# A change to a kernel

A Trainium2 kernel in Tile for eight cores. Each change is traced through the code before it is run; then its result is given, and at the end why.

## The inputs

From the reference program:

~~~python
D_MODEL = 1024
BATCH = 1
SEQ = 1024
DEPTH = 1
D_MIX = D_MODEL
GLA_HEADS = 4
GLA_DV = D_MIX // 2 // GLA_HEADS
GLA_DK = GLA_DV // 2
GLA_RANK = 16
GLA_GATE_TAU = 16.0
GLA_CHUNK = 64
SWA_HEADS = 8
SWA_KV_HEADS = 2
SWA_HEAD_DIM = D_MIX // 2 // SWA_HEADS
SWA_WINDOW = 128
N_EXPERTS = 32
TOP_K = 4
D_FF = D_MODEL
SWIGLU_LIMIT = 7.0
SWIGLU_ALPHA = 1.702
MOE_BLOCK = 128
NORM_EPS = 1e-5
SPLIT_SIZES = (
    GLA_HEADS * GLA_DK,
    GLA_HEADS * GLA_DK,
    GLA_HEADS * GLA_DV,
    GLA_HEADS * GLA_DV,
    GLA_RANK,
    SWA_HEADS * SWA_HEAD_DIM,
    SWA_KV_HEADS * SWA_HEAD_DIM,
    SWA_KV_HEADS * SWA_HEAD_DIM,
)
D_IN = sum(SPLIT_SIZES)
D_CAT = GLA_HEADS * GLA_DV + SWA_HEADS * SWA_HEAD_DIM
kernel_name = "hymba_gla_swa_sink_moe"
_drawn_inputs = setup_float32
def setup_float32(seed: int = 0) -> dict:
    key = jax.random.key(0)
    ks = jax.random.split(key, 20)
    f32 = jnp.float32
    def nrm(k, shape, scale):
        return jax.random.normal(k, shape, f32) * scale
    Ly = DEPTH
    return {
        "x": nrm(ks[0], (BATCH, SEQ, D_MODEL), 1.0),
        "norm1_g": 1.0 + nrm(ks[1], (Ly, D_MODEL), 0.02),
        "w_in": nrm(ks[2], (Ly, D_MODEL, D_IN), D_MODEL ** -0.5),
        "w_alpha_up": nrm(ks[3], (Ly, GLA_RANK, GLA_HEADS * GLA_DK), GLA_RANK ** -0.5),
        "b_alpha": nrm(ks[4], (Ly, GLA_HEADS * GLA_DK), 0.1) + 2.0,
        "gla_norm_g": 1.0 + nrm(ks[5], (Ly, GLA_DV), 0.02),
        "swa_sinks": nrm(ks[6], (Ly, SWA_HEADS), 0.5),
        "swa_norm_g": 1.0 + nrm(ks[7], (Ly, SWA_HEAD_DIM), 0.02),
        "w_out": nrm(ks[8], (Ly, D_CAT, D_MODEL), D_CAT ** -0.5),
        "norm2_g": 1.0 + nrm(ks[9], (Ly, D_MODEL), 0.02),
        "w_router": nrm(ks[10], (Ly, D_MODEL, N_EXPERTS), D_MODEL ** -0.5),
        "b_router": nrm(ks[11], (Ly, N_EXPERTS), 0.01),
        "w_glu": nrm(ks[12], (Ly, N_EXPERTS, D_MODEL, D_FF), D_MODEL ** -0.5),
        "b_glu": nrm(ks[13], (Ly, N_EXPERTS, D_FF), 0.01),
        "w_lin": nrm(ks[14], (Ly, N_EXPERTS, D_MODEL, D_FF), D_MODEL ** -0.5),
        "b_lin": nrm(ks[15], (Ly, N_EXPERTS, D_FF), 0.01),
        "w_down": nrm(ks[16], (Ly, N_EXPERTS, D_FF, D_MODEL), D_FF ** -0.5),
        "b_down": nrm(ks[17], (Ly, N_EXPERTS, D_MODEL), 0.01),
        "final_g": 1.0 + nrm(ks[18], (D_MODEL,), 0.02),
    }
def setup_float32(seed=0):
    import zlib
    import numpy as np
    out = dict(_drawn_inputs(seed))
    spreads = {}
    factors = {'swa_sinks': 8.0, 'b_glu': 8.0, 'b_lin': 22.288, 'b_down': 8.0, 'final_g': 8.439}
    for name, (base, spread) in spreads.items():
        noise = np.random.default_rng([zlib.crc32(name.encode()), seed]).standard_normal(out[name].shape)
        drawn = base * np.exp(spread * noise) if base else spread * noise
        out[name] = __import__('jax').numpy.asarray(drawn.astype(out[name].dtype))
    for name, factor in factors.items():
        out[name] = (out[name] * factor).astype(out[name].dtype)
    return out
def setup_inputs():
    return {k: jnp.asarray(v).astype(jnp.bfloat16) for k, v in setup_float32(0).items()}
~~~

## The kernel

This version passes the check below. Parts that the changes do not touch are left out, as marked.

~~~python
import contextlib
import numpy as np
from concourse import mybir
import concourse.bass as bass
from concourse.libnrt import PhysicalAddress, get_dma_mask_from_physical, logical_to_physical_core_id
BF = mybir.dt.bfloat16
F32 = mybir.dt.float32
FH = mybir.dt.float16
I32 = mybir.dt.int32
AF = mybir.ActivationFunctionType
OP = mybir.AluOpType
AX = mybir.AxisListType
GROUPS = [list(range(8))]
CAP = 256
WA, WB = 112, 56
EPS = 1e-5
BIG = 1e30
def input_shard_spec():
    return {}
def _core_table():
    t = np.zeros((8, 128, 16), np.float32)
    for r in range(8):
        for j in range(8):
            t[r, :, j] = 1.0 if j < r else 0.0
        t[r, :, 8] = BIG if r == 0 else 0.0
        t[r, :, 9] = float(r)
    return t
def kernel(tc, ins, outs):
    nc = tc.nc
    out = outs[0]
    PE, ACT, DVE, POOL, SP = nc.tensor, nc.scalar, nc.vector, nc.gpsimd, nc.sync
    core_d = nc.inline_tensor(_core_table(), name="coretab")
    hn_all = nc.dram_tensor("hn_all", [128, 8, 1024], FH)
    mst = [nc.dram_tensor(f"mst{i}", [8 * w, 2], F32) for i, w in enumerate((WA, WB))]
    y3 = nc.dram_tensor("y3", [8 * WB, 512], BF)
    pid = nc.partition_id()
    x = ins["x"]
    with contextlib.ExitStack() as st_:
# ... lines 39 to 43 left out
        def P(shape, dt, name):
            return sb0.tile(shape, dt, name=name)
        def T(shape, dt, name):
            return sb.tile(shape, dt, name=name)
        def PS(shape, dt=F32, name="ps"):
            return pp.tile(shape, dt, name=name, tag="ps")
        def after(i, j):
            tc.add_manual_dep(i.ins, j.ins.name, mybir.DependencyInfo(mybir.DependencyClass.Sync, mybir.DependencyReason.DATA))
        def order(i, j):
            tc.add_manual_dep(i.ins, j.ins.name, mybir.DependencyInfo(mybir.DependencyClass.NoSync, mybir.DependencyReason.DATA))
        def W(name):
            return wp.tile([128, 8, 1024], BF, name=name, tag="we", bufs=7)
# ... lines 56 to 61 left out
        wA, wS, wVR, wo = W("wA"), W("wS"), W("wVR"), W("wo")
# ... lines 63 to 83 left out
        sinks = T([128, 8], BF, "sinks")
# ... lines 85 to 102 left out
        ORDER = [(k, e) for e in range(4) for k in "gld"]
        def load_w(*idx, gates={}):
            todo = []
            for i in idx:
                kind, e = ORDER[i]
                t = wt[kind, e] = W(f"we{i}")
                src = ins[{"g": "w_glu", "l": "w_lin", "d": "w_down"}[kind]][0, bass.ds(pid * 4 + e, 1)].rearrange("o (c p) f -> (o p) c f", p=128)
                todo += [(q // 8, i, q % 8, t, src) for q in range(16)]
            for n, (h, i, k, t, src) in enumerate(sorted(todo, key=lambda v: v[:3])):
                d = SP.dma_start(out=t[:, k, h * 512:(h + 1) * 512], in_=src[:, k, h * 512:(h + 1) * 512])
                if n in gates:
                    after(d, gates[n])
# ... lines 115 to 128 left out
        ident, tri, ones = (P([128, 128], BF, n) for n in ("ident", "tri", "ones"))
        cmask = T([128, 128], BF, "cmask")
        idh = P([128, 128], FH, "idh")
        DVE.tensor_scalar(out=idh[:], in0=ij[:, 0:128], scalar1=0.0, scalar2=None, op0=OP.is_equal)
        DVE.tensor_scalar(out=ident[:], in0=ij[:, 0:128], scalar1=0.0, scalar2=None, op0=OP.is_equal)
        ident, idh, tri, ones, cmask = ident[:], idh[:], tri[:], ones[:], cmask[:]
        nhalf = P([128, 8], F32, "nhalf")
        DVE.memset(nhalf[:], -0.5)
        junk = P([128, 1024], BF, "junk")
        junk2 = T([128, 1024], BF, "junk2")
        def rms_rstd(ss, n, name, w=1):
            ms = P([128, w], F32, name + "_ms")
            DVE.tensor_scalar(out=ms[:], in0=ss, scalar1=1.0 / n, scalar2=EPS, op0=OP.mult, op1=OP.add)
            r = P([128, w], F32, name + "_r")
            POOL.tensor_tensor(out=r[:], in0=ms[:], in1=nhalf[:, 0:w], op=OP.pow)
            return r
# ... lines 145 to 147 left out
        DVE.scalar_tensor_tensor(out=junk2[:, 0:512], in0=xo[:, 512:1024], scalar=1.0, in1=xo[:, 512:1024], op0=OP.mult, op1=OP.mult,
                                 accum_out=ssx[:, 1:2])
        DVE.tensor_tensor(out=ssx[:, 0:1], in0=ssx[:, 0:1], in1=ssx[:, 1:2], op=OP.add)
        rx = rms_rstd(ssx[:, 0:1], 1024, "n1a")
        u = sb.tile([128, 1024], FH, name="u", tag="u", bufs=1)
        DVE.tensor_scalar(out=u[:, 0:512], in0=xo[:, 0:512], scalar1=rx[:], scalar2=None, op0=OP.mult)
        ACT.activation(u[:, 512:1024], xo[:, 512:1024], AF.Copy, scale=rx[:])
        vec = P([128, 128], F32, "vec")
# ... lines 156 to 158 left out
        def u_transposes(u, w, mid=None):
            tp = [PS([128, 4, 128], FH) for _ in range(2)]
            for k in range(8):
                PE.transpose(tp[k // 4][:, k % 4, :], u[:, k * 128:(k + 1) * 128], idh)
            if mid is not None:
                mid()
            DVE.tensor_tensor(out=uT[:, 0:4, w * 128:(w + 1) * 128], in0=tp[0][:],
                              in1=n1[:, 0:4, None].to_broadcast([128, 4, 128]), op=OP.mult)
            for k in range(4, 8):
                ACT.activation(uT[:, k, w * 128:(w + 1) * 128], tp[1][:, k - 4, :], AF.Copy, scale=n1[:, k:k + 1])
        def vectors():
            vps = PS([128, 10], BF)
            PE.transpose(vps[:], vrow[:], ident[0:10, 0:10])
            DVE.tensor_copy(vec[:, 66:76], vps[:])
        u_transposes(u, 1, vectors)
        uo = lambda k: uT[:, k, 128:256]
# ... lines 175 to 181 left out
        for hp in range(2):
# ... lines 183 to 185 left out
        for hp in range(2):
            PE.matmul(gps[:, hp, :], wau[:, hp * 128:(hp + 1) * 128], zT[:], start=True, stop=True)
        nba = T([128, 2], F32, "nba")
        DVE.tensor_scalar(out=nba[:], in0=vec[:, 74:76], scalar1=-1.0, scalar2=None, op0=OP.mult)
        spl = T([128, 2, 128], F32, "spl")
        for hp in range(2):
            ACT.activation(spl[:, hp, :], gps[:, hp, :], AF.Softplus, bias=nba[:, hp:hp + 1], scale=-1.0)
        ACT.activation(warm2[:], spl[:, 1, 0:1], AF.Exp)
        rst = T([128, 2, 2, 64], F32, "rst")
        DVE.memset(rst[:], 1.0)
        DVE.memset(rst[:, :, :, 0:1], 0.0)
        qpad = T([128, 4, 128], BF, "qpad")
        qin = T([128, 4, 128], BF, "qin")
        sq = T([128, 8, 128], FH, "sq")
        bcs = T([128, 2, 2, 64], F32, "bcs")
        f4 = lambda t: t.rearrange("p a b c -> p (a b c)")
        DVE.tensor_tensor_scan(out=f4(bcs[:]), data0=f4(rst[:]), data1=spl[:].rearrange("p a b -> p (a b)"), initial=0.0,
                               op0=OP.mult, op1=OP.add)
        eb = T([128, 2, 2, 64], F32, "eb")
        enb = T([128, 2, 2, 64], F32, "enb")
        ACT.activation(enb[:], bcs[:], AF.Exp, scale=1.0 / 16)
        eb_i = ACT.activation(eb[:], bcs[:], AF.Exp, scale=-1.0 / 16)
        sx = T([128, 2, 132], BF, "sx")
        Dc = T([128, 2, 1], F32, "Dc")
        for hp in range(2):
            for k in range(8):
                PE.matmul(qps[:, hp, :], wA[:, k, hp * 128:hp * 128 + 128], uo(k), start=k == 0, stop=k == 7)
        vps2 = PS([128, 512])
        for k in range(8):
            PE.matmul(vps2[:], uo(k), wVR[:, k, 0:512], start=k == 0, stop=k == 7)
        keT = T([128, 2, 128], BF, "keT")
        DVE.tensor_tensor(out=keT[:], in0=kps[:], in1=enb[:].rearrange("p a b c -> p a (b c)"), op=OP.mult)
        va = T([128, 512], FH, "va")
        DVE.tensor_copy(va[:], vps2[:])
        DVE.tensor_tensor(out=Dc[:], in0=eb[:, :, 0, 63:64], in1=eb[:, :, 1, 63:64], op=OP.mult)
        ktl = T([128, 2, 128], FH, "ktl")
        for hp in range(2):
            DVE.tensor_scalar(out=ktl[:, hp, 0:64], in0=keT[:, hp, 0:64], scalar1=Dc[:, hp, :], scalar2=None, op0=OP.mult)
            DVE.tensor_scalar(out=ktl[:, hp, 64:128], in0=keT[:, hp, 64:128], scalar1=eb[:, hp, 1, 63:64], scalar2=None, op0=OP.mult)
        ktp = PS([128, 2, 128], FH)
        for hp in range(2):
            PE.transpose(ktp[:, hp, :], ktl[:, hp, :], idh)
        ktn = T([128, 2, 128], FH, "ktn")
        DVE.tensor_copy(ktn[:], ktp[:])
        sps = PS([128, 2, 256])
        for hp in range(2):
            PE.matmul(sps[:, hp, :], ktn[:, hp, :], va[:, hp * 256:(hp + 1) * 256], start=True, stop=True)
        DVE.tensor_copy(sx[:, :, 128:129], Dc[:])
        DVE.tensor_tensor(out=sx[:, :, 129:130], in0=Dc[:], in1=sx[:, :, 128:129], op=OP.subtract)
        DVE.memset(sx[:, :, 130:132], 0.0)
        DVE.tensor_copy(sx[0:64, :, 0:128], sps[0:64, :, 0:128])
        ACT.activation(sx[64:128, :, 0:128], sps[64:128, :, 128:256], AF.Copy)
        sall = T([128, 8, 264], BF, "sall")
        with tc.collective(replica_groups=GROUPS, shared_outs=[sall[:]], sems=1, stream="st") as cc:
            (recv,) = cc.sems
            sxf = sx[:].rearrange("p a b -> p (a b)")
            cc.remote_dma_broadcast_einops(sall[:], sxf, remote_sem=recv, repeat="R p f -> S p R f")
            cc.wait_inc(recv, 16, acquire=[sall[:]])
        DVE.memset(qpad[:], 0.0)
        DVE.memset(qin[:], 0.0)
        DVE.memset(sq[:], 0.0)
        for hp in range(2):
            for hf in range(2):
                p0 = hf * 64
                DVE.scalar_tensor_tensor(out=qpad[p0:p0 + 64, 2 * hp + hf, :], in0=qps[p0:p0 + 64, hp, :], scalar=0.125,
                                         in1=eb[p0:p0 + 64, hp].rearrange("p a b -> p (a b)"), op0=OP.mult, op1=OP.mult)
        for hp in range(2):
            q2 = slice(2 * hp, 2 * hp + 2)
            DVE.tensor_copy(qin[:, q2, 0:64], qpad[:, q2, 0:64])
            DVE.tensor_scalar(out=qin[:, q2, 64:128], in0=qpad[:, q2, 64:128], scalar1=eb[:, hp, 0, 63:64], scalar2=None, op0=OP.mult)
        ssp = T([128, 2], F32, "ssp")
        up = sb.tile([128, 1024], FH, name="up", tag="u", bufs=1)
        after(ACT.activation(junk[:], xp[:], AF.Square, accum_out=ssp[:, 0:1]), eb_i)
        rp_ = rms_rstd(ssp[:, 0:1], 1024, "n1b")
        DVE.tensor_scalar(out=up[:], in0=xp[:], scalar1=rp_[:], scalar2=None, op0=OP.mult)
        for j in range(4):
# ... lines 262 to 268 left out
        DVE.tensor_scalar(out=cmask, in0=ij[:, 0:128], scalar1=0.0, scalar2=None, op0=OP.is_ge)
# ... lines 270 to 273 left out
        At = T([128, 4, 128], FH, "At")
        DVE.tensor_tensor(out=At[:], in0=aps_[:], in1=cmask[:, None, :].to_broadcast([128, 4, 128]), op=OP.mult)
# ... lines 276 to 278 left out
        kT = T([128, 256], FH, "kT")
        ACT.activation(kT[:], kp[:], AF.Copy)
        rel = T([128, 256], F32, "rel")
        DVE.tensor_scalar(out=rel[:], in0=ij[:], scalar1=-1.0, scalar2=128.0, op0=OP.mult, op1=OP.add)
        m1 = T([128, 256], F32, "m1")
        DVE.tensor_scalar(out=m1[:], in0=rel[:], scalar1=0.0, scalar2=BIG, op0=OP.is_lt, op1=OP.mult)
        DVE.tensor_tensor(out=m1[:], in0=m1[:], in1=rel[:], op=OP.add)
        DVE.tensor_scalar(out=rel[:], in0=rel[:], scalar1=127.5, scalar2=BIG, op0=OP.is_gt, op1=OP.mult)
        relb = T([128, 256], BF, "relb")
        DVE.tensor_tensor(out=relb[:], in0=m1[:], in1=rel[:], op=OP.add)
        DVE.tensor_scalar(out=relb[:, 0:128], in0=relb[:, 0:128], scalar1=core[:, 8:9], scalar2=None, op0=OP.add)
        bias = T([128, 8, 256], BF, "bias")
        for h in range(8):
            DVE.tensor_scalar(out=bias[:, h, :], in0=relb[:], scalar1=-(2.0 ** -(h + 1)), scalar2=None, op0=OP.mult)
        vp = PS([128, 2, 128])
        for w in range(2):
            for k in range(8):
                PE.matmul(vp[:, w, :], uT[:, k, w * 128:(w + 1) * 128], wS[:, k, 640:768], start=k == 0, stop=k == 7)
        vb = T([128, 2, 128], FH, "vb")
        ACT.activation(vb[:], vp[:], AF.Copy)
        vps = PS([128, 74], BF)
        PE.transpose(vps[:], vrb[:], ident[0:74, 0:74])
        DVE.tensor_copy(vec[:, 0:66], vps[:, 0:66])
        n2c = P([128, 8], F32, "n2c")
        DVE.tensor_copy(n2c[:], vps[:, 66:74])
        mx = T([128, 8], F32, "mx")
        nm = T([128, 8], F32, "nm")
        den = T([128, 8], F32, "den")
        es = T([128, 8], F32, "es")
        pr = T([128, 8, 256], FH, "pr")
        def softmax(b):
            b2 = slice(2 * b, 2 * b + 2)
            sp_ = PS([128, 2, 256])
            for i in range(2):
                h = 2 * b + i
                PE.matmul(sp_[:, i, :], sq[:, h, :], kT[:], start=True, stop=False)
                PE.matmul(sp_[:, i, :], ident, bias[:, h, :], start=False, stop=True)
            ri = DVE.tensor_reduce(out=mx[:, b2], in_=sp_[:], axis=AX.X, op=OP.max)
            if b == 2:
                after(ri, sfx_i)
            DVE.tensor_tensor(out=mx[:, b2], in0=mx[:, b2], in1=sinks[:, b2], op=OP.max)
            DVE.tensor_scalar(out=nm[:, b2], in0=mx[:, b2], scalar1=-1.0, scalar2=None, op0=OP.mult)
            for i in range(2):
                h = 2 * b + i
                ACT.activation(pr[:, h, :], sp_[:, i, :], AF.Exp, bias=nm[:, h:h + 1], accum_out=den[:, h:h + 1])
        softmax(0)
        softmax(1)
        sal = sall[:].rearrange("p r (a b) -> p r a b", a=2)
        dm = T([128, 8, 2], F32, "dm")
        mk = core[:, 0:8][:, :, None].to_broadcast([128, 8, 2])
        DVE.tensor_tensor(out=dm[:], in0=sal[:, :, :, 128], in1=sal[:, :, :, 129], op=OP.add)
        DVE.scalar_tensor_tensor(out=dm[:], in0=dm[:], scalar=-1.0, in1=mk, op0=OP.add, op1=OP.mult)
        DVE.tensor_scalar(out=dm[:], in0=dm[:], scalar1=1.0, scalar2=None, op0=OP.add)
        sfx = T([128, 8, 2], F32, "sfx")
        DVE.memset(sfx[:], 1.0)
        for j in range(5, -1, -1):
            DVE.tensor_tensor(out=sfx[:, j, :], in0=sfx[:, j + 1, :], in1=dm[:, j + 1, :], op=OP.mult)
        sfx_i = DVE.tensor_tensor(out=sfx[:], in0=sfx[:], in1=mk, op=OP.mult)
        softmax(2)
        softmax(3)
        DVE.tensor_tensor(out=es[:], in0=sinks[:], in1=mx[:], op=OP.subtract)
        ACT.activation(es[:], es[:], AF.Exp)
        rp = PS([128, 512])
        for k in range(8):
            PE.matmul(rp[:], uo(k), wVR[:, k, 512:1024], start=k == 0, stop=k == 7)
        sg = T([128, 512], F32, "sg")
        ACT.activation(sg[:], rp[:], AF.Tanh, scale=0.5)
        dg = T([128, 7, 2, 128], FH, "dg")
        for hp in range(2):
            for j in range(7):
                di = (POOL if j in (2, 5) else DVE).tensor_scalar(out=dg[:, j, hp, :], in0=idh, scalar1=sfx[:, j, hp:hp + 1], scalar2=None, op0=OP.mult)
        sip = PS([128, 2, 128])
        for hp in range(2):
            for j in range(7):
                PE.matmul(sip[:, hp, :], dg[:, j, hp, :], sal[:, j, hp, 0:128], start=j == 0, stop=j == 6)
        Sb = T([128, 2, 128], BF, "Sb")
        DVE.tensor_copy(Sb[:], sip[:])
        si_ = DVE.tensor_scalar(out=sg[:], in0=sg[:], scalar1=0.5, scalar2=0.5, op0=OP.mult, op1=OP.add)
        after(si_, di)
        DVE.tensor_tensor(out=sg[:], in0=sg[:], in1=rp[:], op=OP.mult)
        oa = PS([128, 4, 128])
        for h in range(4):
            PE.matmul(oa[:, h, :], At[:, h, :], va[:, h * 128:(h + 1) * 128], start=True, stop=False)
            PE.matmul(oa[:, h, :], qin[:, h, :], Sb[:, h // 2, :], start=False, stop=True)
        cat = T([128, 1024], FH, "cat")
        cT = T([128, 8, 128], FH, "cT")
        ssa = T([128, 4], F32, "ssa")
        for h in range(4):
            ACT.activation((junk2 if h % 2 else junk)[:, h * 128:(h + 1) * 128], oa[:, h, :], AF.Square, accum_out=ssa[:, h:h + 1])
        ra = rms_rstd(ssa[:], 128, "na", 4)
        cpg = PS([128, 4, 128], FH)
        for h in range(4):
            DVE.scalar_tensor_tensor(out=cat[:, h * 128:(h + 1) * 128], in0=oa[:, h, :], scalar=ra[:, h:h + 1],
                                     in1=sg[:, h * 128:(h + 1) * 128], op0=OP.mult, op1=OP.mult)
            PE.transpose(cpg[:, h, :], cat[:, h * 128:(h + 1) * 128], idh)
        ACT.activation(cT[:, 0:4, :], cpg[:], AF.Copy, scale=vec[:, 64:65])
        hps = [PS([128, 512]) for _ in range(2)]
        def out_proj(k0, k1):
            for nh in range(2):
                for k in range(k0, k1):
                    PE.matmul(hps[nh][:], cT[:, k, :], wo[:, k, nh * 512:(nh + 1) * 512], start=k == 0, stop=k == 7)
        ede = T([128, 8], F32, "ede")
        pT = T([128, 16, 128], FH, "pT")
        ssb = T([128, 8], F32, "ssb")
        on2 = T([128, 8, 64], F32, "on2")
        rb = T([128, 8], F32, "rb")
        after(DVE.tensor_tensor(out=den[:], in0=den[:], in1=es[:], op=OP.add), di)
        DVE.scalar_tensor_tensor(out=ede[:], in0=den[:], scalar=64.0 * EPS, in1=den[:], op0=OP.mult, op1=OP.mult)
        opsl, h4s = [], [slice(0, 4), slice(4, 8)]
        for b in range(2):
            tp = [PS([128, 4, 128], FH) for _ in range(2)]
            for i in range(8):
                hh = b * 8 + i
                PE.transpose(tp[i // 4][:, i % 4, :], pr[:, hh // 2, (hh % 2) * 128:(hh % 2) * 128 + 128], idh)
            DVE.tensor_copy(pT[:, b * 8:b * 8 + 4, :], tp[0][:])
            if b:
                ACT.activation(pT[:, b * 8 + 4:b * 8 + 8, :], tp[1][:], AF.Copy)
            else:
                DVE.tensor_copy(pT[:, b * 8 + 4:b * 8 + 8, :], tp[1][:])
            ops = PS([128, 4, 64])
            for i in range(4):
                for w in range(2):
                    PE.matmul(ops[:, i, :], pT[:, 2 * (4 * b + i) + w, :], vb[:, w, b * 64:(b + 1) * 64], start=w == 0, stop=w == 1)
            opsl.append(ops)
            h4 = h4s[b]
            ACT.activation(on2[:, h4, :], ops[:], AF.Square)
            DVE.tensor_reduce(out=ssb[:, h4], in_=on2[:, h4, :], axis=AX.X, op=OP.add)
            DVE.tensor_tensor(out=ssb[:, h4], in0=ssb[:, h4], in1=ede[:, h4], op=OP.add)
            DVE.tensor_scalar(out=ssb[:, h4], in0=ssb[:, h4], scalar1=1.0 / 64, scalar2=None, op0=OP.mult)
            POOL.tensor_tensor(out=rb[:, h4], in0=ssb[:, h4], in1=nhalf[:, 0:4], op=OP.pow)
        out_proj(0, 4)
        for b in range(2):
            DVE.tensor_tensor(out=cat[:, 512 + b * 256:768 + b * 256].rearrange("p (h f) -> p h f", h=4), in0=opsl[b][:],
                              in1=rb[:, h4s[b], None].to_broadcast([128, 4, 64]), op=OP.mult)
            cps = PS([128, 2, 128], FH)
            for k in range(2):
                c0 = 512 + b * 256 + k * 128
                PE.transpose(cps[:, k, :], cat[:, c0:c0 + 128], idh)
            ACT.activation(cT[:, 4 + 2 * b:6 + 2 * b, :], cps[:], AF.Copy, scale=vec[:, 65:66])
            if b == 0:
                out_proj(4, 6)
        DVE.tensor_scalar(out=tri, in0=ij[:, 0:128], scalar1=0.0, scalar2=None, op0=OP.is_gt)
        DVE.memset(ones, 1.0)
        DVE.tensor_scalar(out=blc[:], in0=vec[:, 32:64], scalar1=1.0, scalar2=None, op0=OP.add)
        itk = P([128, 128], FH, "itk")
        POOL.iota(itk[:], [[8, 128]], base=0, channel_multiplier=0, allow_small_or_imprecise_dtypes=True)
        iota1 = P([128, 2, 128], BF, "iota1")
        POOL.iota(iota1[:], [[128, 2], [1, 128]], base=1, channel_multiplier=0, allow_small_or_imprecise_dtypes=True)
        rbase = P([128, 4, 8], F32, "rbase")
        POOL.iota(rbase[:, 0:3, :], [[0, 3], [WA, 8]], base=-2048, channel_multiplier=0, allow_small_or_imprecise_dtypes=True)
        POOL.iota(rbase[:, 3, :], [[WB, 8]], base=-2048 - WB, channel_multiplier=0, allow_small_or_imprecise_dtypes=True)
        tokf = P([128, 8], F32, "tokf")
        POOL.iota(tokf[:], [[1, 8]], base=0, channel_multiplier=8, allow_small_or_imprecise_dtypes=True)
        val = P([128, 4, 8, 3], FH, "val")
        DVE.tensor_copy(val[:, :, :, 1], tokf[:, None, :].to_broadcast([128, 4, 8]))
        rst8 = P([128, 4, 8], F32, "rst8")
        DVE.memset(rst8[:], 1.0)
# ... lines 436 to 440 left out
        DVE.tensor_tensor(out=trim[:], in0=tri, in1=ones, op=OP.subtract)
# ... lines 442 to 446 left out
        POOL.tensor_scalar(out=xr[:], in0=xo[:], scalar1=rx[:], scalar2=None, op0=OP.mult)
        erx = T([128, 1], F32, "erx")
        DVE.scalar_tensor_tensor(out=erx[:], in0=rx[:], scalar=EPS, in1=rx[:], op0=OP.mult, op1=OP.mult)
        wrn = T([128, 8, 32], FH, "wrn")
        DVE.tensor_tensor(out=wrn[:], in0=wrt, in1=n2c[:, :, None].to_broadcast([128, 8, 32]), op=OP.mult)
        htp = [PS([128, 4, 128], FH) for _ in range(2)]
        for nh in range(2):
# ... lines 454 to 463 left out
        after(DVE.tensor_tensor(out=hxg[:, 0:512], in0=h1x[:, 0:512], in1=n2b[:, 0:512], op=OP.mult), hT_i)
        ms2 = T([128, 2], F32, "ms2")
        r2 = T([128, 1], F32, "r2")
        DVE.tensor_scalar(out=ms2[:, 0:1], in0=ss2[:, 0:1], scalar1=1.0 / 1024, scalar2=erx[:], op0=OP.mult, op1=OP.add)
        mi = DVE.scalar_tensor_tensor(out=ms2[:, 1:2], in0=ss2[:, 1:2], scalar=1.0 / 1024, in1=ms2[:, 0:1], op0=OP.mult, op1=OP.add)
        POOL.tensor_tensor(out=r2[:], in0=ms2[:, 1:2], in1=nhalf[:, 0:1], op=OP.pow)
        after(DVE.tensor_tensor(out=hxg[:, 512:1024], in0=h1x[:, 512:1024], in1=n2b[:, 512:1024], op=OP.mult), mi)
# ... lines 471 to 477 left out
        def send_hn(half):
            rows = slice(32, 128) if half else slice(0, 32)
            hn_cc.remote_dma_broadcast_einops(hn_all[rows, :, :], hnb[rows, :], remote_sem=hn_cc.sems[half], repeat="R p f -> S p R f")
# ... lines 481 to 485 left out
        DVE.scalar_tensor_tensor(out=lg[:], in0=lp[:], scalar=r2[:], in1=brt[:], op0=OP.mult, op1=OP.add)
# ... lines 487 to 496 left out
        DVE.tensor_scalar(out=nmx[:], in0=m8[:, 0:1], scalar1=-1.0, scalar2=None, op0=OP.mult)
# ... lines 498 to 500 left out
        DVE.scalar_tensor_tensor(out=eg[:], in0=eg[:], scalar=1.0, in1=mko[:], op0=OP.mult, op1=OP.mult, accum_out=sge[:])
        DVE.reciprocal(sge[:], sge[:])
        G = P([128, 32], F32, "G")
        DVE.tensor_scalar(out=G[:], in0=eg[:], scalar1=sge[:], scalar2=None, op0=OP.mult)
        Gb = P([128, 32], FH, "Gb")
        Gb_i = DVE.tensor_copy(Gb[:], G[:])
        for nh in range(2):
# ... lines 508 to 510 left out
        for q, t in ((2, mall[:]), (0, hn_all[0:32, :, :]), (1, hn_all[32:128, :, :]), (3, gall[:])):
            hn_cc.wait_inc(hn_cc.sems[q], 16, acquire=[t])
        hn_cm.__exit__(None, None, None)
        at_cm.__exit__(None, None, None)
# ... lines 515 to 523 left out
        DVE.tensor_tensor_scan(out=fl(cum[:]), data0=fl(rst8[:]), data1=fl(msk[:]), initial=0.0, op0=OP.mult, op1=OP.add)
# ... lines 525 to 531 left out
        def windows():
            DVE.tensor_copy(shf[:, 1, :], msk[:, 0, :])
            DVE.tensor_tensor(out=shf[:, 2, :], in0=msk[:, 0, :], in1=msk[:, 1, :], op=OP.add)
            PE.matmul(psw[:, 0, :], tri, fl(msk[:]), start=True, stop=False)
            PE.matmul(psw[:, 0, :], ones, fl(shf[:]), start=False, stop=True)
            PE.matmul(psw[:, 1, 0:4], ones, cum[:, :, 7], start=True, stop=True)
            DVE.tensor_tensor(out=fl(wr[:]), in0=psw[:, 0, :], in1=fl(rbase[:]), op=OP.add)
            DVE.scalar_tensor_tensor(out=val[:, :, :, 0], in0=psw[:, 0, :].rearrange("p (a b) -> p a b", b=8), scalar=float(WA),
                                     in1=wr[:], op0=OP.is_lt, op1=OP.mult)
            DVE.tensor_scalar(out=cnf[:], in0=psw[:, 1, 0:4], scalar1=float(CAP), scalar2=1.0, op0=OP.min, op1=OP.max)
            DVE.tensor_copy(cni[:], cnf[:])
        BL = [(0, 128), (128, CAP - 128)]
# ... lines 544 to 552 left out
        def send_meta(e):
            for b, (s0, sn) in enumerate(BL):
                ph = e // 3
                i = POOL.indirect_dma_start(out=mst[ph][:, :], out_offset=bass.IndirectOffsetOnAxis(ap=sidx[e, b], axis=0),
                                            in_=meta[e][0:sn, b, :], in_offset=None, bounds_check=8 * (WB if ph else WA) - 1, oob_is_err=False)
                for q in mdone.setdefault(ph, []):
                    tc.declare_no_dep(i.ins, q.ins, reason="the window rows of two row blocks are disjoint")
                mdone[ph].append(i)
        meta = {}
        def expert_idx(e):
            Pm = sb.tile([128, 8, CAP], BF, name=f"Pm{e}", tag="Pm", bufs=2)
            ip = PS([128, 2, 3])
            for r in range(8):
                pop[e, r] = DVE.tensor_scalar(out=Pm[:, r, :].rearrange("p (a b) -> p a b", b=128), in0=iota1[:], scalar1=posm[:, e, r:r + 1],
                                  scalar2=None, op0=OP.is_equal)
            def count_mm(o, c0, c1):
                for b, (s0, sn) in enumerate(BL):
                    for r in range(8):
                        PE.matmul(o[0:sn, b, c0:c1], Pm[:, r, s0:s0 + sn], val[:, e, r, c0:c1], start=r == 0, stop=r == 7)
# ... lines 572 to 576 left out
            for b, (s0, sn) in enumerate(BL):
                gidx[e, b], sidx[e, b] = gi[0:sn, b:b + 1], si[0:sn, b:b + 1]
                t = sb.tile([128, 1024], FH, name=f"xg{e}{b}", tag="xg", bufs=6)
# ... lines 580 to 590 left out
        def expert_x(e):
            xt = sb.tile([128, 8, CAP], BF, name=f"xt{e}", tag="xt", bufs=2)
            for b, (s0, sn) in enumerate(BL):
                tp = [PS([128, 4, 128], FH) for _ in range(2)]
                for k in range(8):
                    PE.transpose(tp[k // 4][:, k % 4, :], xg[e, b][:, k * 128:(k + 1) * 128], idh)
                ACT.activation(xt[:, 0:4, s0:s0 + sn], tp[0][:], AF.Copy)
                DVE.tensor_copy(xt[:, 4:8, s0:s0 + sn], tp[1][:])
            xT[e] = xt
        reg = {}
        gi_i = {}
        def load_counts(nm_, eng):
            for j in range(4):
                v = eng.value_load(cni[0:1, j:j + 1])
                q = eng.shape_register(j)
                eng.move_shape([q], [[(1, v)]])
                reg[nm_, j] = q
# ... lines 608 to 643 left out
        def down_last(e):
# ... lines 645 to 647 left out
            def back(dc):
                if dc % 4 == 0:
                    ty[dc // 4] = [PS([128, 4, 128], BF) for _ in range(2)]
                for b, (s0, sn) in enumerate(BL):
                    PE.transpose(ty[dc // 4][b][:, dc % 4, :], yt[:, dc, s0:s0 + 128], ident)
            def emit(h):
                for b, (s0, sn) in enumerate(BL):
                    y = sb.tile([128, 4, 128], BF, name=f"yl{h}{b}", tag="y", bufs=4)
# ... lines 656 to 665 left out
            def mm(yp, dc, f0, f1):
                for f in range(f0, f1):
                    PE.matmul(dyn(yp[:, 0:CAP], "pe", e), wd[:, f, dc * 128:(dc + 1) * 128], dyn(hid[:, f, :], "pe", e),
                              start=f == 0, stop=f == 7)
# ... lines 670 to 690 left out
        def down(e):
            wd, hid, yt = wt["d", e], hids[e], yts[0]
            ty = []
            def back(dc):
                if dc == 0:
                    ty.extend(PS([128, 8, 128], BF) for _ in range(2))
                for b, (s0, sn) in enumerate(BL):
                    PE.transpose(ty[b][:, dc, :], yt[:, dc, s0:s0 + 128], ident)
            def mm(yp, dc, f0, f1):
                for f in range(f0, f1):
                    PE.matmul(dyn(yp[:, 0:CAP], "pe", e), wd[:, f, dc * 128:(dc + 1) * 128], dyn(hid[:, f, :], "pe", e),
                              start=f == 0, stop=f == 7)
# ... lines 703 to 721 left out
            for b in (0, 1):
                s0, sn = BL[b]
                y = sb.tile([128, 8, 128], BF, name=f"y{e}{b}", tag="y", bufs=4)
# ... lines 725 to 733 left out
        def exchange(dst, srcs, a, b, name, behind=()):
            with tc.collective(replica_groups=GROUPS, shared_outs=dst, sems=len(dst), stream=name) as cc:
                for d, src, sem in zip(dst, srcs, cc.sems):
                    cc.remote_dma_broadcast_einops(d, src, remote_sem=sem, rearrange="R (S a b) d -> S (R b) a d", sizes={"S": 8, "a": a, "b": b})
                    for j in behind:
                        order(cc.last_trigger, j)
                for d, sem in zip(dst, cc.sems):
                    cc.wait_inc(sem, 16, acquire=[d])
        hb = [T([128, 8, CAP], BF, f"hid{i}") for i in range(2)]
        for e in range(4):
# ... lines 744 to 746 left out
        for e in range(4):
# ... lines 748 to 770 left out
            if e == 0:
# ... lines 772 to 792 left out
                GT = T([32, 128], FH, "GT")
                DVE.tensor_copy(GT[:], gtp[:])
                mr = [T([128, 7, 2], F32, "mr0"), T([112, 4, 2], F32, "mr1")]
                with tc.collective(replica_groups=GROUPS, shared_outs=[mr[0][:], mr[1][:]], sems=2, stream="mt") as cc:
# ... lines 797 to 799 left out
                    for ph in range(2):
                        cc.wait_inc(cc.sems[ph], 16, acquire=[mr[ph][:]])
            if e == 2:
                sc = T([128, 11, 128], FH, "sc")
# ... lines 804 to 863 left out
        for nh in range(2):
# ... lines 865 to 868 left out
        for nh in range(2):
# ... lines 870 to 876 left out
        for nh in range(2):
# ... lines 878 to 880 left out
        DVE.tensor_tensor(out=hg[:, hs[0]], in0=h1[:, hs[0]], in1=fgb[:, hs[0]], op=OP.mult)
        DVE.tensor_scalar(out=ms3[:, 0:1], in0=ss3[:, 0:1], scalar1=1.0 / 1024, scalar2=EPS, op0=OP.mult, op1=OP.add)
        mi = DVE.scalar_tensor_tensor(out=ms3[:, 1:2], in0=ss3[:, 1:2], scalar=1.0 / 1024, in1=ms3[:, 0:1], op0=OP.mult, op1=OP.add)
        POOL.tensor_tensor(out=r3[:], in0=ms3[:, 1:2], in1=nhalf[:, 0:1], op=OP.pow)
        after(DVE.tensor_tensor(out=hg[:, hs[1]], in0=h1[:, hs[1]], in1=fgb[:, hs[1]], op=OP.mult), mi)
        ACT.activation(fo[:, hs[0]], hg[:, hs[0]], AF.Copy, scale=r3[:])
        DVE.tensor_scalar(out=fo[:, hs[1]], in0=hg[:, hs[1]], scalar1=r3[:], scalar2=None, op0=OP.mult)
        SP.dma_start(out=out[0, 0:128], in_=fo[:])
        with tc.collective(replica_groups=GROUPS, shared_outs=[fall[:]], sems=2, stream="fin") as cc:
            for arm in tc.SwitchCoreId([mybir.EngineType.Pool], n=128):
# ... lines 891 to 895 left out
                if r == 0:
                    cc.wait_entry_barrier(synchronizes=[])
                else:
                    cc.remote_dma(fall[:, r, :], fo[:], remote_sem=cc.sems[r // 4], pid=pa.pnc, routing_id=pa.rid, dma_engine_mask=lanes(r))
                if r == 0:
                    for g in range(2):
                        cc.wait_inc(cc.sems[g], sum(bin(lanes(q)).count("1") for q in range(4 * g, 4 * g + 4) if q), acquire=[fall[:, 4 * g:4 * g + 4, :]])
        for a, b in ((1, 4), (4, 8)):
            SP.dma_start(out=out[0, a * 128:b * 128].rearrange("(r p) f -> p r f", p=128), in_=fall[:, a:b, :])
~~~

## The check

Each version is built for the chip and then run in the instruction-level simulator with its race detector on. The run must end, and the outputs must be finite and agree with the reference within bounds. A version can fail by a data race, a semaphore race, a deadlock, NaN or inf, wrong values, a read of memory that it has not written, or a refusal by the build. The simulator fills memory that was never written with NaN and refuses most reads of bytes that still belong to an earlier tile. Tile gives a tile its slot at its first write; tiles of one tag take their slots in the order in which the code first writes them, while other ready work may be reordered; a deadlock over slots is found when the kernel is built. The race detector takes semaphore waits and drains, with what follows from them, as order. Queue order serves between TensorE's matmuls and transposes, except in the row-tile case below; on another engine it does not order a compute instruction's write after an earlier compute instruction's read, whatever the distance. It also counts as data races, when nothing orders them, two engines on one PSUM bank and 32-partition quadrant, reads included; two matmuls from different row tiles of one tiling mode into one bank and quadrant; and two Pool instructions in which different Q7 cores both read or both write the same 16 partitions, the cores being counted from each operand's start partition. A wait on an engine's compute instruction covers its earlier compute instructions. Most reads of SBUF or PSUM bytes last written under another tensor's name are refused, padding included.

## Change 1, to the kernel above

~~~diff
--- before.py
+++ after.py
@@ -205,8 +205,10 @@
         enb = T([128, 2, 2, 64], F32, "enb")
         ACT.activation(enb[:], bcs[:], AF.Exp, scale=1.0 / 16)
         eb_i = ACT.activation(eb[:], bcs[:], AF.Exp, scale=-1.0 / 16)
-        sx = T([128, 2, 132], BF, "sx")
-        Dc = T([128, 2, 1], F32, "Dc")
+        sx32 = T([128, 2, 66], F32, "sx")
+        sx = sx32[:].bitcast(BF)
+        Dc = sx32[:, :, 64:65]
+        DVE.memset(sx32[:, :, 65:66], 0.0)
         for hp in range(2):
             for k in range(8):
                 PE.matmul(qps[:, hp, :], wA[:, k, hp * 128:hp * 128 + 128], uo(k), start=k == 0, stop=k == 7)
@@ -217,10 +219,10 @@
         DVE.tensor_tensor(out=keT[:], in0=kps[:], in1=enb[:].rearrange("p a b c -> p a (b c)"), op=OP.mult)
         va = T([128, 512], FH, "va")
         DVE.tensor_copy(va[:], vps2[:])
-        DVE.tensor_tensor(out=Dc[:], in0=eb[:, :, 0, 63:64], in1=eb[:, :, 1, 63:64], op=OP.mult)
+        DVE.tensor_tensor(out=Dc, in0=eb[:, :, 0, 63:64], in1=eb[:, :, 1, 63:64], op=OP.mult)
         ktl = T([128, 2, 128], FH, "ktl")
         for hp in range(2):
-            DVE.tensor_scalar(out=ktl[:, hp, 0:64], in0=keT[:, hp, 0:64], scalar1=Dc[:, hp, :], scalar2=None, op0=OP.mult)
+            DVE.tensor_scalar(out=ktl[:, hp, 0:64], in0=keT[:, hp, 0:64], scalar1=sx32[:, hp, 64:65], scalar2=None, op0=OP.mult)
             DVE.tensor_scalar(out=ktl[:, hp, 64:128], in0=keT[:, hp, 64:128], scalar1=eb[:, hp, 1, 63:64], scalar2=None, op0=OP.mult)
         ktp = PS([128, 2, 128], FH)
         for hp in range(2):
@@ -230,17 +232,15 @@
         sps = PS([128, 2, 256])
         for hp in range(2):
             PE.matmul(sps[:, hp, :], ktn[:, hp, :], va[:, hp * 256:(hp + 1) * 256], start=True, stop=True)
-        DVE.tensor_copy(sx[:, :, 128:129], Dc[:])
-        DVE.tensor_tensor(out=sx[:, :, 129:130], in0=Dc[:], in1=sx[:, :, 128:129], op=OP.subtract)
-        DVE.memset(sx[:, :, 130:132], 0.0)
         DVE.tensor_copy(sx[0:64, :, 0:128], sps[0:64, :, 0:128])
         ACT.activation(sx[64:128, :, 0:128], sps[64:128, :, 128:256], AF.Copy)
-        sall = T([128, 8, 264], BF, "sall")
-        with tc.collective(replica_groups=GROUPS, shared_outs=[sall[:]], sems=1, stream="st") as cc:
+        sall32 = T([128, 8, 132], F32, "sall")
+        sall = sall32[:].bitcast(BF)
+        with tc.collective(replica_groups=GROUPS, shared_outs=[sall32[:]], sems=1, stream="st") as cc:
             (recv,) = cc.sems
-            sxf = sx[:].rearrange("p a b -> p (a b)")
-            cc.remote_dma_broadcast_einops(sall[:], sxf, remote_sem=recv, repeat="R p f -> S p R f")
-            cc.wait_inc(recv, 16, acquire=[sall[:]])
+            sxf = sx32[:].rearrange("p a b -> p (a b)")
+            cc.remote_dma_broadcast_einops(sall32[:], sxf, remote_sem=recv, repeat="R p f -> S p R f")
+            cc.wait_inc(recv, 16, acquire=[sall32[:]])
         DVE.memset(qpad[:], 0.0)
         DVE.memset(qin[:], 0.0)
         DVE.memset(sq[:], 0.0)
@@ -301,120 +301,158 @@
         DVE.tensor_copy(vec[:, 0:66], vps[:, 0:66])
         n2c = P([128, 8], F32, "n2c")
         DVE.tensor_copy(n2c[:], vps[:, 66:74])
+        class Keep:
+            def __init__(self, eng):
+                self.eng = eng
+            def __getattr__(self, name):
+                f = getattr(self.eng, name)
+                return lambda *a, **k: tc.keep_in_program_order(f(*a, **k))
+        kPE, kACT, kDVE, kPOOL = (Keep(e) for e in (PE, ACT, DVE, POOL))
         mx = T([128, 8], F32, "mx")
         nm = T([128, 8], F32, "nm")
         den = T([128, 8], F32, "den")
         es = T([128, 8], F32, "es")
         pr = T([128, 8, 256], FH, "pr")
-        def softmax(b):
-            b2 = slice(2 * b, 2 * b + 2)
+        sps_ = []
+        for b in range(4):
             sp_ = PS([128, 2, 256])
+            sps_.append(sp_)
             for i in range(2):
                 h = 2 * b + i
-                PE.matmul(sp_[:, i, :], sq[:, h, :], kT[:], start=True, stop=False)
-                PE.matmul(sp_[:, i, :], ident, bias[:, h, :], start=False, stop=True)
-            ri = DVE.tensor_reduce(out=mx[:, b2], in_=sp_[:], axis=AX.X, op=OP.max)
-            if b == 2:
-                after(ri, sfx_i)
-            DVE.tensor_tensor(out=mx[:, b2], in0=mx[:, b2], in1=sinks[:, b2], op=OP.max)
-            DVE.tensor_scalar(out=nm[:, b2], in0=mx[:, b2], scalar1=-1.0, scalar2=None, op0=OP.mult)
+                kPE.matmul(sp_[:, i, :], sq[:, h, :], kT[:], start=True, stop=False)
+                kPE.matmul(sp_[:, i, :], ident, bias[:, h, :], start=False, stop=True)
+        def row_max(b):
+            b2 = slice(2 * b, 2 * b + 2)
+            kDVE.tensor_reduce(out=mx[:, b2], in_=sps_[b][:], axis=AX.X, op=OP.max)
+        def neg_max(b):
+            b2 = slice(2 * b, 2 * b + 2)
+            kDVE.tensor_tensor(out=mx[:, b2], in0=mx[:, b2], in1=sinks[:, b2], op=OP.max)
+            kDVE.tensor_scalar(out=nm[:, b2], in0=mx[:, b2], scalar1=-1.0, scalar2=None, op0=OP.mult)
+        def exps(b):
             for i in range(2):
                 h = 2 * b + i
-                ACT.activation(pr[:, h, :], sp_[:, i, :], AF.Exp, bias=nm[:, h:h + 1], accum_out=den[:, h:h + 1])
-        softmax(0)
-        softmax(1)
-        sal = sall[:].rearrange("p r (a b) -> p r a b", a=2)
-        dm = T([128, 8, 2], F32, "dm")
+                kACT.activation(pr[:, h, :], sps_[b][:, i, :], AF.Exp, bias=nm[:, h:h + 1], accum_out=den[:, h:h + 1])
+        sal = sall.rearrange("p r (a b) -> p r a b", a=2)
+        sal32 = sall32[:].rearrange("p r (a b) -> p r a b", a=2)
         mk = core[:, 0:8][:, :, None].to_broadcast([128, 8, 2])
-        DVE.tensor_tensor(out=dm[:], in0=sal[:, :, :, 128], in1=sal[:, :, :, 129], op=OP.add)
-        DVE.scalar_tensor_tensor(out=dm[:], in0=dm[:], scalar=-1.0, in1=mk, op0=OP.add, op1=OP.mult)
-        DVE.tensor_scalar(out=dm[:], in0=dm[:], scalar1=1.0, scalar2=None, op0=OP.add)
-        sfx = T([128, 8, 2], F32, "sfx")
-        DVE.memset(sfx[:], 1.0)
-        for j in range(5, -1, -1):
-            DVE.tensor_tensor(out=sfx[:, j, :], in0=sfx[:, j + 1, :], in1=dm[:, j + 1, :], op=OP.mult)
-        sfx_i = DVE.tensor_tensor(out=sfx[:], in0=sfx[:], in1=mk, op=OP.mult)
-        softmax(2)
-        softmax(3)
-        DVE.tensor_tensor(out=es[:], in0=sinks[:], in1=mx[:], op=OP.subtract)
-        ACT.activation(es[:], es[:], AF.Exp)
+        dm = T([128, 16, 2], F32, "dm")
+        p2 = T([128, 13, 2], F32, "p2")
+        p4 = T([128, 11, 2], F32, "p4")
+        p4m = T([128, 8, 2], F32, "p4m")
+        sfx = T([128, 7, 2], FH, "sfx")
+        dg = T([128, 7, 2, 128], FH, "dg")
         rp = PS([128, 512])
         for k in range(8):
-            PE.matmul(rp[:], uo(k), wVR[:, k, 512:1024], start=k == 0, stop=k == 7)
+            kPE.matmul(rp[:], uo(k), wVR[:, k, 512:1024], start=k == 0, stop=k == 7)
         sg = T([128, 512], F32, "sg")
-        ACT.activation(sg[:], rp[:], AF.Tanh, scale=0.5)
-        dg = T([128, 7, 2, 128], FH, "dg")
+        DVE.memset(dm[:, 8:16, :], 1.0)
+        row_max(0)
+        neg_max(0)
+        exps(0)
+        kDVE.scalar_tensor_tensor(out=dm[:, 0:8, :], in0=sal32[:, :, :, 64], scalar=-1.0, in1=mk, op0=OP.add, op1=OP.mult)
+        row_max(1)
+        kDVE.tensor_scalar(out=dm[:, 0:8, :], in0=dm[:, 0:8, :], scalar1=1.0, scalar2=None, op0=OP.add)
+        kDVE.tensor_tensor(out=mx[:, 2:4], in0=mx[:, 2:4], in1=sinks[:, 2:4], op=OP.max)
+        kDVE.tensor_tensor(out=p2[:], in0=dm[:, 1:14, :], in1=dm[:, 2:15, :], op=OP.mult)
+        kDVE.tensor_scalar(out=nm[:, 2:4], in0=mx[:, 2:4], scalar1=-1.0, scalar2=None, op0=OP.mult)
+        exps(1)
+        kACT.activation(sg[:], rp[:], AF.Tanh, scale=0.5)
+        kDVE.tensor_tensor(out=p4[:], in0=p2[:, 0:11, :], in1=p2[:, 2:13, :], op=OP.mult)
+        kDVE.tensor_tensor(out=p4m[:], in0=p4[:, 0:8, :], in1=mk, op=OP.mult)
+        kDVE.tensor_tensor(out=sfx[:], in0=p4m[:, 0:7, :], in1=p4[:, 4:11, :], op=OP.mult)
+        for hp in range(2):
+            kDVE.tensor_tensor(out=dg[:, :, hp, :], in0=idh[:, None, :].to_broadcast([128, 7, 128]),
+                               in1=sfx[:, :, hp, None].to_broadcast([128, 7, 128]), op=OP.mult)
+        row_max(2)
+        neg_max(2)
+        exps(2)
+        row_max(3)
+        neg_max(3)
+        exps(3)
+        kDVE.tensor_tensor(out=es[:], in0=sinks[:], in1=mx[:], op=OP.subtract)
+        kACT.activation(es[:], es[:], AF.Exp)
+        sip = PS([128, 2, 128])
         for hp in range(2):
             for j in range(7):
-                di = (POOL if j in (2, 5) else DVE).tensor_scalar(out=dg[:, j, hp, :], in0=idh, scalar1=sfx[:, j, hp:hp + 1], scalar2=None, op0=OP.mult)
-        sip = PS([128, 2, 128])
-        for hp in range(2):
-            for j in range(7):
-                PE.matmul(sip[:, hp, :], dg[:, j, hp, :], sal[:, j, hp, 0:128], start=j == 0, stop=j == 6)
+                kPE.matmul(sip[:, hp, :], dg[:, j, hp, :], sal[:, j, hp, 0:128], start=j == 0, stop=j == 6)
         Sb = T([128, 2, 128], BF, "Sb")
-        DVE.tensor_copy(Sb[:], sip[:])
-        si_ = DVE.tensor_scalar(out=sg[:], in0=sg[:], scalar1=0.5, scalar2=0.5, op0=OP.mult, op1=OP.add)
-        after(si_, di)
-        DVE.tensor_tensor(out=sg[:], in0=sg[:], in1=rp[:], op=OP.mult)
+        kDVE.tensor_copy(Sb[:], sip[:])
         oa = PS([128, 4, 128])
         for h in range(4):
-            PE.matmul(oa[:, h, :], At[:, h, :], va[:, h * 128:(h + 1) * 128], start=True, stop=False)
-            PE.matmul(oa[:, h, :], qin[:, h, :], Sb[:, h // 2, :], start=False, stop=True)
+            kPE.matmul(oa[:, h, :], At[:, h, :], va[:, h * 128:(h + 1) * 128], start=True, stop=False)
+            kPE.matmul(oa[:, h, :], qin[:, h, :], Sb[:, h // 2, :], start=False, stop=True)
+        kDVE.tensor_scalar(out=sg[:], in0=sg[:], scalar1=0.5, scalar2=0.5, op0=OP.mult, op1=OP.add)
+        kDVE.tensor_tensor(out=sg[:], in0=sg[:], in1=rp[:], op=OP.mult)
         cat = T([128, 1024], FH, "cat")
         cT = T([128, 8, 128], FH, "cT")
         ssa = T([128, 4], F32, "ssa")
         for h in range(4):
-            ACT.activation((junk2 if h % 2 else junk)[:, h * 128:(h + 1) * 128], oa[:, h, :], AF.Square, accum_out=ssa[:, h:h + 1])
-        ra = rms_rstd(ssa[:], 128, "na", 4)
-        cpg = PS([128, 4, 128], FH)
-        for h in range(4):
-            DVE.scalar_tensor_tensor(out=cat[:, h * 128:(h + 1) * 128], in0=oa[:, h, :], scalar=ra[:, h:h + 1],
-                                     in1=sg[:, h * 128:(h + 1) * 128], op0=OP.mult, op1=OP.mult)
-            PE.transpose(cpg[:, h, :], cat[:, h * 128:(h + 1) * 128], idh)
-        ACT.activation(cT[:, 0:4, :], cpg[:], AF.Copy, scale=vec[:, 64:65])
-        hps = [PS([128, 512]) for _ in range(2)]
-        def out_proj(k0, k1):
-            for nh in range(2):
-                for k in range(k0, k1):
-                    PE.matmul(hps[nh][:], cT[:, k, :], wo[:, k, nh * 512:(nh + 1) * 512], start=k == 0, stop=k == 7)
+            kACT.activation((junk2 if h % 2 else junk)[:, h * 128:(h + 1) * 128], oa[:, h, :], AF.Square, accum_out=ssa[:, h:h + 1])
         ede = T([128, 8], F32, "ede")
         pT = T([128, 16, 128], FH, "pT")
         ssb = T([128, 8], F32, "ssb")
         on2 = T([128, 8, 64], F32, "on2")
         rb = T([128, 8], F32, "rb")
-        after(DVE.tensor_tensor(out=den[:], in0=den[:], in1=es[:], op=OP.add), di)
-        DVE.scalar_tensor_tensor(out=ede[:], in0=den[:], scalar=64.0 * EPS, in1=den[:], op0=OP.mult, op1=OP.mult)
         opsl, h4s = [], [slice(0, 4), slice(4, 8)]
-        for b in range(2):
+        def pr_transposes(b):
             tp = [PS([128, 4, 128], FH) for _ in range(2)]
             for i in range(8):
                 hh = b * 8 + i
-                PE.transpose(tp[i // 4][:, i % 4, :], pr[:, hh // 2, (hh % 2) * 128:(hh % 2) * 128 + 128], idh)
-            DVE.tensor_copy(pT[:, b * 8:b * 8 + 4, :], tp[0][:])
-            if b:
-                ACT.activation(pT[:, b * 8 + 4:b * 8 + 8, :], tp[1][:], AF.Copy)
-            else:
-                DVE.tensor_copy(pT[:, b * 8 + 4:b * 8 + 8, :], tp[1][:])
+                kPE.transpose(tp[i // 4][:, i % 4, :], pr[:, hh // 2, (hh % 2) * 128:(hh % 2) * 128 + 128], idh)
+            return tp
+        def values(b):
             ops = PS([128, 4, 64])
             for i in range(4):
                 for w in range(2):
-                    PE.matmul(ops[:, i, :], pT[:, 2 * (4 * b + i) + w, :], vb[:, w, b * 64:(b + 1) * 64], start=w == 0, stop=w == 1)
+                    kPE.matmul(ops[:, i, :], pT[:, 2 * (4 * b + i) + w, :], vb[:, w, b * 64:(b + 1) * 64], start=w == 0, stop=w == 1)
             opsl.append(ops)
-            h4 = h4s[b]
-            ACT.activation(on2[:, h4, :], ops[:], AF.Square)
-            DVE.tensor_reduce(out=ssb[:, h4], in_=on2[:, h4, :], axis=AX.X, op=OP.add)
-            DVE.tensor_tensor(out=ssb[:, h4], in0=ssb[:, h4], in1=ede[:, h4], op=OP.add)
-            DVE.tensor_scalar(out=ssb[:, h4], in0=ssb[:, h4], scalar1=1.0 / 64, scalar2=None, op0=OP.mult)
-            POOL.tensor_tensor(out=rb[:, h4], in0=ssb[:, h4], in1=nhalf[:, 0:4], op=OP.pow)
+        tp = pr_transposes(0)
+        kDVE.tensor_copy(pT[:, 0:4, :], tp[0][:])
+        kDVE.tensor_copy(pT[:, 4:8, :], tp[1][:])
+        values(0)
+        kACT.activation(on2[:, 0:4, :], opsl[0][:], AF.Square)
+        msa = T([128, 4], F32, "msa")
+        ra = T([128, 4], F32, "ra")
+        kDVE.tensor_scalar(out=msa[:], in0=ssa[:], scalar1=1.0 / 128, scalar2=EPS, op0=OP.mult, op1=OP.add)
+        kPOOL.tensor_tensor(out=ra[:], in0=msa[:], in1=nhalf[:, 0:4], op=OP.pow)
+        tp = pr_transposes(1)
+        kDVE.tensor_copy(pT[:, 8:12, :], tp[0][:])
+        kACT.activation(pT[:, 12:16, :], tp[1][:], AF.Copy)
+        values(1)
+        kDVE.tensor_tensor(out=den[:], in0=den[:], in1=es[:], op=OP.add)
+        kACT.activation(on2[:, 4:8, :], opsl[1][:], AF.Square)
+        kDVE.tensor_reduce(out=ssb[:, 0:4], in_=on2[:, 0:4, :], axis=AX.X, op=OP.add)
+        kDVE.scalar_tensor_tensor(out=ede[:], in0=den[:], scalar=64.0 * EPS, in1=den[:], op0=OP.mult, op1=OP.mult)
+        cpg = PS([128, 4, 128], FH)
+        def gla_cat(h):
+            kDVE.scalar_tensor_tensor(out=cat[:, h * 128:(h + 1) * 128], in0=oa[:, h, :], scalar=ra[:, h:h + 1],
+                                      in1=sg[:, h * 128:(h + 1) * 128], op0=OP.mult, op1=OP.mult)
+            kPE.transpose(cpg[:, h, :], cat[:, h * 128:(h + 1) * 128], idh)
+        def swa_ms(h4):
+            kDVE.tensor_tensor(out=ssb[:, h4], in0=ssb[:, h4], in1=ede[:, h4], op=OP.add)
+            kDVE.tensor_scalar(out=ssb[:, h4], in0=ssb[:, h4], scalar1=1.0 / 64, scalar2=None, op0=OP.mult)
+        gla_cat(0)
+        gla_cat(1)
+        kDVE.tensor_reduce(out=ssb[:, 4:8], in_=on2[:, 4:8, :], axis=AX.X, op=OP.add)
+        swa_ms(slice(0, 8))
+        kPOOL.tensor_tensor(out=rb[:], in0=ssb[:], in1=nhalf[:], op=OP.pow)
+        gla_cat(2)
+        gla_cat(3)
+        kACT.activation(cT[:, 0:4, :], cpg[:], AF.Copy, scale=vec[:, 64:65])
+        hps = [PS([128, 512]) for _ in range(2)]
+        def out_proj(k0, k1):
+            for nh in range(2):
+                for k in range(k0, k1):
+                    kPE.matmul(hps[nh][:], cT[:, k, :], wo[:, k, nh * 512:(nh + 1) * 512], start=k == 0, stop=k == 7)
         out_proj(0, 4)
         for b in range(2):
-            DVE.tensor_tensor(out=cat[:, 512 + b * 256:768 + b * 256].rearrange("p (h f) -> p h f", h=4), in0=opsl[b][:],
-                              in1=rb[:, h4s[b], None].to_broadcast([128, 4, 64]), op=OP.mult)
+            kDVE.tensor_tensor(out=cat[:, 512 + b * 256:768 + b * 256].rearrange("p (h f) -> p h f", h=4), in0=opsl[b][:],
+                               in1=rb[:, h4s[b], None].to_broadcast([128, 4, 64]), op=OP.mult)
             cps = PS([128, 2, 128], FH)
             for k in range(2):
                 c0 = 512 + b * 256 + k * 128
-                PE.transpose(cps[:, k, :], cat[:, c0:c0 + 128], idh)
-            ACT.activation(cT[:, 4 + 2 * b:6 + 2 * b, :], cps[:], AF.Copy, scale=vec[:, 65:66])
+                kPE.transpose(cps[:, k, :], cat[:, c0:c0 + 128], idh)
+            kACT.activation(cT[:, 4 + 2 * b:6 + 2 * b, :], cps[:], AF.Copy, scale=vec[:, 65:66])
             if b == 0:
                 out_proj(4, 6)
         DVE.tensor_scalar(out=tri, in0=ij[:, 0:128], scalar1=0.0, scalar2=None, op0=OP.is_gt)
~~~

### Trace

1. The hunks in order.
 - Lines 205-212: `sx` becomes a BF view of `sx32`, F32 [128,2,66]. `Dc` is column 64, and column 65 is memset to 0.
 - Lines 217-226: `Dc` is written through the view, and `ktl` takes `sx32[:, hp, 64:65]` as its scalar.
 - Lines 230-246: the hi/lo split of `Dc` goes. `sall32` is F32 [128,8,132] with a BF view `sall`, and the collective sends F32.
 - The long hunk has a `Keep` wrapper, four score tiles of tag "ps" written first, and `rp` moved up. A product tree replaces the suffix loop, and one DVE product per `hp` builds `dg`. `ra`/`msa`, one eight-wide `rb`, and a new order for softmax, values and cat follow. The `after` edges on `di` and `sfx_i` go.

2. Bytes of `sx32`. One row `a` is 66 F32 = 264 bytes = 132 BF. The view's columns 0:128 are F32 columns 0:64; `Dc` at column 64 is BF 128:130; the zero at column 65 is BF 130:132. Does anything go out unwritten? Partitions 0:64 of 0:128 come from the DVE copy, and 64:128 from the ACT copy. Column 64 comes from `DVE.tensor_tensor(out=Dc, ...)` and column 65 from `DVE.memset(sx32[:, :, 65:66], 0.0)`, both over all partitions and both values of `a`. All 528 bytes are written, all through views of one tile.

3. The send. `sxf` is [128,132] F32, and the output [128,8,132] matches "S p R f" with R = 8 and f = 132, the same 528 bytes per rank as 264 BF. `recv` is still waited at 16 and the acquire names `sall32[:]`. Readers use `sall` (BF, b = 132) and `sal32` (b = 66), both views of that tile. `sal32[:, :, :, 64]` is [128,8,2], exactly the sent `Dc`. The matmul reads BF columns 0:128, so the float bits of `Dc` are never taken as bf16. The decay travels in full F32, so the high-plus-low addition is not needed.

4. Is the product tree the same as the removed loop? The old loop gave `sfx[j] = dm[j+1]*...*dm[6]` for the slots used, with later entries 1, and the mask was then multiplied into all of them. The new `dm` has 16 rows: 0:8 are computed and 8:16 memset to 1.0. `p2[k] = dm[k+1]dm[k+2]` for k = 0..12, and `p4[k] = p2[k]p2[k+2]` is `dm[k+1..k+4]` for k = 0..10. `sfx[j] = p4m[j]*p4[j+4]` is `mk[j]` times `dm[j+1..j+8]`.
 - j = 0: rows 1..8; row 8 is 1.
 - j = 3: rows 4..11; 8..11 are 1.
 - j = 6: rows 7..14; `p4[10]` reads `p2[10]` and `p2[12]`, whose last row is 14.
 Row 7 has mask 7 < r, false for every r, so it is 1. The product agrees and no index passes its tile.

5. Precision of `sfx` in fp16. The old code rounded 1·sfx into an FH `dg`; the new one rounds into FH `sfx` and multiplies by 1 or 0. The diagonal is the same value, and off-diagonal entries are finite times 0. The factors are at most 1, so there is no overflow. `p2`, `p4` and `p4m` stay F32, and no reduction accumulates in a narrow type.

6. Operands of `dg`. `idh[:, None, :]` is [128,1,128] broadcast to [128,7,128], and `sfx[:, :, hp, None]` is [128,7,1] broadcast likewise; the output `dg[:, :, hp, :]` is [128,7,128]. All three are SBUF tensors at partition 0. The quadrant hazard that the Trainium skill gives in "VectorE: DVE Perf Modes" needs two SBUF inputs starting in different quadrants, which is not so here. The loop's `sfx[:, j, hp:hp+1]` scalars are gone, so fp16 `sfx` is not a scalar operand anywhere printed.

7. PSUM slots. The pool's depth is on a left-out line; PSUM has eight banks. First writes go sp0..sp3, rp, sip, oa, tp pair, ops0, tp pair, ops1, cpg, hps0, hps1, cps0, cps1. Can a tile need a slot whose holder waits on it? Up to oa there are seven. sp0..sp3 are freed by `exps(0..3)`, which need only scores, `sinks` and, by DVE order, the received `dm`; none needs `sip`. sip is freed by the `Sb` copy, and rp by the `sg` product placed before the `pT` copies. At the second tp pair the holders are oa, ops0 and that pair: four. At hps1 they are at most oa, cpg, ops0, ops1 and two hps: six, with oa freed by `gla_cat(3)`. cps0 and cps1 then fit. With eight slots nothing blocks, and six would also suffice.

8. Does program order make a cycle? The PE order is scores, rp, sip, oa, transposes 0, values 0, transposes 1, values 1, cpg transposes, projection. DVE reaches `dg` after row_max 0 and 1, and does all of softmax before `Sb`. `Sb` needs sip, which needs only `dg` and `sal`. `sg` follows, then the `pT` copies from transposes 0, which come after oa on PE. `msa` needs `ssa`, whose ACT squares precede the `on2` square. The Pool's `ra` needs `msa`, and `gla_cat(0)` needs `ra`. The ACT copy of `pT[:, 12:16]` stands after `on2[:, 0:4]`, which needs values 0, earlier on PE than transposes 1. `gla_cat(0)` on DVE waits for nothing later than values 1. `swa_ms(slice(0, 8))` has both reductions and `ede` above it, and the Pool's `rb` comes after `ra`. Every edge goes back in code order, so there is no cycle. A wait for remote states inside the DVE order is also safe: each core's send needs nothing from its own receive.

9. Bank sharing and accumulation. Each score bank sees PE, then the DVE reduction, then the ACT Exp that needs `nm` from it. For oa, ACT squares precede `ra`, and DVE reads after it. ops0 and ops1 have the ACT square before the DVE cat product through `on2`, `ssb` and `rb`. rp has the DVE product after tanh because it reads `sg`. cpg is written by PE only, until the ACT copy after the fourth transpose. These are data chains, and where none exists, as between the ACT square of one head of oa and PE's matmuls of another, Tile serializes the same-bank pair within the tile, so no two engines meet in a bank. In one bank the first matmul of a later group clears bits for the whole bank on the quadrants it writes, as the Trainium skill's PSUM page says. The loops finish head i before head i+1 starts, so no open sum is lost; the two hps accumulations sit in different tiles.

10. Removed order. `after(ri, sfx_i)`, `after(si_, di)` and the one on `den` tied instructions that share no bytes, or whose data (`den`, `es`) still carry a dependency. In-place `ssb`, `sg`, `es`, `dm` and `mx` are tile accesses, so their waits come with the data. The Pool operations on `ra` and `rb` start at partition 0, so each core keeps its own partitions.

11. First reads. `nm`, `mx` and `den` are full before `es`; `ssa` is filled by four squares; `ede` is written before `swa_ms`; `dm[:, 8:16]` is memset before `p2`. `h4s` still exists for the final cat loop. No printed later line uses `di`, `sfx_i`, `si_` or a `Dc` tile. SBUF growth is a few hundred bytes, and the total cannot be formed.

12. Weighing. No fault was met. The riskiest new access is `sal32[:, :, :, 64]` read as F32 from received bytes; `cc.wait_inc(recv, 16, acquire=[sall32[:]])` on the same tile closes it, with the `Dc` write into `sx32` before the send. What remains is whether the unseen space total and `keep_in_program_order` accept this. The forecast is a pass.

Verdict before the run: it passes the check (chance of passing: 83 in 100).

### Result

The version passed the check.

## Why change 1 passed

A near version produced NaN or inf:

~~~text
concourse.bass_interp.WorkerFailure: Worker process crashed during simulation: 5 (exit code 1)
Worker 5 raised bass_rust.NonfiniteError: sx_335 has 1 nan elements, 0.002959280303030303%
~~~

From that version to this one:

~~~diff
--- before.py
+++ after.py
@@ -237,9 +237,9 @@
         sall32 = T([128, 8, 132], F32, "sall")
         sall = sall32[:].bitcast(BF)
-        with tc.collective(replica_groups=GROUPS, shared_outs=[sall], sems=1, stream="st") as cc:
+        with tc.collective(replica_groups=GROUPS, shared_outs=[sall32[:]], sems=1, stream="st") as cc:
             (recv,) = cc.sems
-            sxf = sx.rearrange("p a b -> p (a b)")
-            cc.remote_dma_broadcast_einops(sall, sxf, remote_sem=recv, repeat="R p f -> S p R f")
-            cc.wait_inc(recv, 16, acquire=[sall])
+            sxf = sx32[:].rearrange("p a b -> p (a b)")
+            cc.remote_dma_broadcast_einops(sall32[:], sxf, remote_sem=recv, repeat="R p f -> S p R f")
+            cc.wait_inc(recv, 16, acquire=[sall32[:]])
         DVE.memset(qpad[:], 0.0)
         DVE.memset(qin[:], 0.0)
~~~

The place most likely to break is the state record that mixes types: `Dc` is now an F32 in column 64 of `sx32`, beside bf16 state. Read as bf16, the low half of an arbitrary F32 can have an all-ones exponent and be NaN although `Dc` is finite.

The near version sent `sx.rearrange("p a b -> p (a b)")`, the bf16 view. Its message reports one NaN in `sx_335`, 0.00295928%. One of 128 × 264 = 33792 bf16 elements is exactly that share, so the count was taken over the bf16 view. The message does not name the element, but the passing run leaves only a low half of `Dc`. There `Dc` passes as F32, so its upper halves are finite; column 65 is zero; and a NaN in the bf16 state of worker 5 would fail that run at the matmul over `sal[:, j, hp, 0:128]`.

Here `sxf = sx32[:].rearrange("p a b -> p (a b)")` sends F32, and `shared_outs`, the destination and `acquire` are F32 too. `Dc` is then checked as the number it is, and a word of two finite bf16 values is finite too, since its exponent comes from the upper one. Both versions move the same 528 bytes per partition. Later readers respect the types: the matmul takes `sal[:, j, hp, 0:128]`, the decay `sal32[:, :, :, 64]`.

The deciding rule, that the simulator tests a sent operand in its access pattern's dtype, is on no skill page: it is read from the message, which names the sent tile and gives the bf16 share, and from the diff, which changes only the collective's operands.

On a chip. No chip run of this version is shown, and a pass in the simulator leaves that open.

The trace in hindsight. The forecast was right, and no step's conclusion is false. Step 7 is wrong in one detail: it says that the exps need only scores, `sinks` and the received `dm`, but in the kept ACT order `exps(2)` and `exps(3)` also stand behind the tanh, which reads `rp`. Since `rp` is written right after the four score tiles and needs none of them freed with six or eight slots, no cycle follows. Step 3 came nearest to the deciding point: it recounted the 528 bytes and noted that the float bits of `Dc` "are never taken as bf16". It closed this for the matmul read only. It gave the F32 send as a matter of equal bytes, not as what keeps the simulator's finite test off the halves of `Dc`, which the near version shows to be the real risk. Step 12 therefore named the read of `sal32` rather than the send.

The result settles, for the build and simulator, the unseen SBUF total, the pool depth in step 7 and `tc.keep_in_program_order`, doubts that rested on left-out lines or the builder.

To carry over. When an F32 value is packed into a tile beside bf16 data, check the dtype of every access pattern that reads or sends those bytes, the collective's operands included: a finite F32 may hold a NaN half when viewed as bf16.
